# A change to a kernel

A Trainium2 kernel in raw Bass. Each change is traced through the code before it is run; then its result is given, and at the end why.

## The inputs

From the reference program:

~~~python
D_MODEL = 2048
BATCH = 1
SEQ = 256
DEPTH = 1
CHUNK = 64
HEAD_DIM = 128
N_MIX_HEADS = D_MODEL // HEAD_DIM
SB_HEADS = N_MIX_HEADS // 2
RET_HEADS = N_MIX_HEADS - SB_HEADS
SB_WIDTH = SB_HEADS * HEAD_DIM
RET_WIDTH = RET_HEADS * HEAD_DIM
MIX_WIDTH = SB_WIDTH + RET_WIDTH
IN_WIDTH = 3 * SB_WIDTH + 4 * RET_WIDTH
Q_BLOCK = 128
ROPE_THETA = 10000.0
PEER_HEADS = 8
PEER_KEYS = 128
PEER_EXPERTS = PEER_KEYS * PEER_KEYS
PEER_KEY_DIM = 256
PEER_HALF = PEER_KEY_DIM // 2
PEER_TOPK = 16
PEER_TOKEN_BLOCK = 128
LN_EPS = 1e-5
NORM_EPS = 1e-6
DEEPNORM_ALPHA = (2.0 * DEPTH) ** 0.25
DEEPNORM_BETA = (8.0 * DEPTH) ** -0.25
kernel_name = 'hybrid_sb_retention_peer_block'
_drawn_inputs = setup_inputs
def setup_inputs(seed: int = 0) -> dict:
    key = jax.random.key(seed)
    ks = jax.random.split(key, 14)
    f32 = jnp.float32
    def nrm(k, shape, scale):
        return scale * jax.random.normal(k, shape, f32)
    return {
        'x': jax.random.normal(ks[0], (BATCH, SEQ, D_MODEL), f32),
        'w_in': nrm(ks[1], (DEPTH, D_MODEL, IN_WIDTH), D_MODEL ** -0.5),
        'sb_norm_w': 1.0 + nrm(ks[2], (DEPTH, SB_WIDTH), 0.02),
        'ret_norm_w': 1.0 + nrm(ks[3], (DEPTH, RET_WIDTH), 0.02),
        'w_out': nrm(ks[4], (DEPTH, MIX_WIDTH, D_MODEL), DEEPNORM_BETA * MIX_WIDTH ** -0.5),
        'ln1_w': 1.0 + nrm(ks[5], (DEPTH, D_MODEL), 0.02),
        'ln1_b': nrm(ks[6], (DEPTH, D_MODEL), 0.02),
        'w_pq': nrm(ks[7], (DEPTH, D_MODEL, PEER_HEADS * PEER_KEY_DIM), D_MODEL ** -0.5),
        'sub_keys': nrm(ks[8], (DEPTH, PEER_HEADS, 2, PEER_KEYS, PEER_HALF), PEER_HALF ** -0.5),
        'expert_u': nrm(ks[9], (DEPTH, PEER_EXPERTS, D_MODEL), D_MODEL ** -0.5),
        'expert_v': nrm(ks[10], (DEPTH, PEER_EXPERTS, D_MODEL), DEEPNORM_BETA),
        'ln2_w': 1.0 + nrm(ks[11], (DEPTH, D_MODEL), 0.02),
        'ln2_b': nrm(ks[12], (DEPTH, D_MODEL), 0.02),
    }
def setup_inputs(seed=0):
    import zlib
    import numpy as np
    out = dict(_drawn_inputs(seed))
    spreads = {}
    factors = {'ret_norm_w': 3.145, 'ln2_w': 8.46, 'ln2_b': 8.457, 'sb_norm_w': 2.842}
    for name, (base, spread) in spreads.items():
        noise = np.random.default_rng([zlib.crc32(name.encode()), seed]).standard_normal(out[name].shape)
        drawn = base * np.exp(spread * noise) if base else spread * noise
        out[name] = __import__('jax').numpy.asarray(drawn.astype(out[name].dtype))
    for name, factor in factors.items():
        out[name] = (out[name] * factor).astype(out[name].dtype)
    return out
~~~

## The kernel

This version passes the check below. Parts that the changes do not touch are left out, as marked.

~~~python
from contextlib import ExitStack
import numpy as np
import concourse.bass as bass
from concourse import mybir
P = 128
SEQ, D = 256, 2048
TB = SEQ // P
KT = D // P
HD = 128
SBH, RTH = 8, 8
INW = 3 * SBH * HD + 4 * RTH * HD
CHUNK = 64
PH, PKEYS, TOPK = 8, 128, 16
SETS = 2 * PH
EXPERTS = PKEYS * PKEYS
NT = EXPERTS // P
COLS = 512
ALPHA = 2.0 ** 0.25
LN_EPS, NORM_EPS = 1e-5, 1e-6
SCALE = HD ** -0.5
BIG = 1e30
LOWEST = -3.4e38
G_IN, G_OUT, G_PQ = INW // COLS, D // COLS, D // COLS
Q_OUT = G_IN * KT
Q_PQ = Q_OUT + G_OUT * KT
Q_U = Q_PQ + G_PQ * KT
Q_V = Q_U + NT * 4
RAWS, SPLITS = 4, 4
PAIRS = NT // 2
PAIRS_A = 18
SOFT = TB * PH // 2
TABLE_PIECES, PIECE = 3, 1536
SB_AT = 4
RT_AT = SB_AT + SBH
AT_TURN, AT_Z, AT_SUMS, AT_VALUES = 2, 4, 9, 13
ROUND = TB * TOPK
GATE_SLOTS = 3
ZEROS = 24
PACKED = TOPK // 2
FULL, PART = 0, 1
HB = P // 2
# ... lines 42 to 48 stand in the diff
FIRST_STEP = 2
APPLIED_AHEAD = 48
AT_MIX0, AT_MIX1, AT_X1 = 24, 11, 3
HALF = KT // 2
HELD = 4
HELD_AT = NT - HELD
END_LOADS = 40
SHIFTS, RSTDS = 0, 4
ROWS = 4
DMA1, DMA4 = 16, 16 * ROWS
X1_OUT = 16 * TB * 2 * ROWS
X1_IN = 16 * 3
F_X, F_MIX, F_X1, F_Q = 0, 8, 16, 24
EARLY = 6
KEY_BANK = (0, 1, 6, 7)
AT_Q, AT_SCORE, AT_Q_OUT = 3, 6, 8
Q_RANK = Q_PQ + KT + 8
SCORED = (11, 12, 27, 28, 43, 44)
STAGED = (12, 13, 17, 22, 28, 30, 34, 39, 45)
KEPT = (17, 22, 26, 30, 34, 39, 44)
def layer_kernel(nc, x, w_in, sb_norm_w, ret_norm_w, w_out, ln1_w, ln1_b, w_pq, sub_keys,
                 expert_u, expert_v, ln2_w, ln2_b, tables, small_tables, out):
    f32, f32r, u32 = mybir.dt.float32, mybir.dt.float32r, mybir.dt.uint32
    ACT, ALU, AX = mybir.ActivationFunctionType, mybir.AluOpType, mybir.AxisListType
    ctx = ExitStack()
    with ctx:
        base = 16640
        def at(name, shape, dt, offset):
            return nc.alloc_sbuf_tensor_at(name, [P, *shape], dt, offset=offset)
        A_HI, A_LO = base, base + 16384
        RAW, SPL = base + 32768, base + 49152
        KEEP = base + 65536
        W0 = KEEP + 15872
        act_both = at("act_both", [KT, 2, SEQ], f32r, A_HI)
        act_hi, act_lo = act_both[:, :, 0, :], act_both[:, :, 1, :]
        raw = at("raw", [RAWS, 2, COLS], f32, RAW)
        split_hi = at("split_hi", [SPLITS, COLS], f32r, SPL)
        split_lo = at("split_lo", [SPLITS, COLS], f32r, SPL + 8192)
# ... lines 87 to 92 left out
        gates = [at(f"gates{i}", [2, DENSE], f32, KEEP + (1024, 2560, 13312)[i]) for i in range(GATE_SLOTS)]
        picked = at("picked", [3, HB], u32, KEEP + 14848)
        picked_gate = at("picked_gate", [HB], f32, KEEP + 15616)
        picked_act = at("picked_act", [HB], f32, KEEP + 12544)
        picked_w = at("picked_w", [HB], f32, KEEP + 12288)
        halves = at("halves", [4, SEQ], f32, KEEP + 9216)
        zeros = at("zeros", [4, SEQ], f32, KEEP + 9216)
        wsplit = at("wsplit", [4, WCOLS], f32r, KEEP + 5120)
        wexp = at("wexp", [NT, DENSE], f32, W0)
# ... lines 102 to 104 left out
        x_nat = at("x_nat", [TB, D], f32, W0 + 57344)
        mixed = at("mixed", [TB, D], f32, W0 + 73728)
        x1_cols = at("x1_cols", [TB, D], f32, W0 + 73728)
        cst = at("cst", [4608], f32, W0 + 90112)
        norm_w = at("norm_w", [D], f32, W0 + 108544)
# ... lines 110 to 115 left out
        bn_sb = at("bn_sb", [TB, SBH * 6], f32, W0 + 127744)
        moments_sb = at("moments_sb", [TB, SBH, 2], f32, W0 + 128128)
        ln_w = at("ln_w", [D], f32, W0)
        ln_b = at("ln_b", [D], f32, W0 + 8192)
        held_hi = at("held_hi", [HALF, COLS], f32r, W0 + 16384)
        held_lo = at("held_lo", [HALF, COLS], f32r, W0 + 32768)
        q_nat = at("q_nat", [TB, D], f32, W0 + 16384)
        q_t = at("q_t", [KT, SEQ], f32, W0 + 32768)
        u_cols = at("u_cols", [RAWS, 2, COLS], f32, W0 + 57344)
        keys_t = at("keys_t", [SETS, PKEYS], f32, W0 + 49152)
        keys_nat = at("keys_nat", [SETS, HD], f32, W0 + 90112)
        scores = at("scores", [TB, SETS, PKEYS], f32, W0 + 98304)
        T0 = W0 + 114688
        idx_f = at("idx_f", [TB * PH, 2, TOPK], f32, T0 + 2048)
        best = at("best", [TB * PH, TOPK], f32, T0 + 4096)
        pos_u = at("pos_u", [TB * PH, TOPK], u32, T0 + 5120)
        pos_i = at("pos_i", [2, TB * PH, TOPK], u32, T0 + 8192)
        cand = at("cand", [TOPK, TOPK], f32, T0 + 10240)
        top_v = at("top_v", [2, TOPK], f32, T0 + 11264)
        rest = at("rest", [256], f32, T0 + 11392)
        gsum = at("gsum", [2, TB * PH], f32, T0 + 14464)
        head_s = at("head_s", [2, 2, PKEYS], f32, W0 + 90112)
        head_i = at("head_i", [2, 2, TOPK], u32, W0 + 92160)
# ... lines 139 to 145 stand in the diff
        ln2w = at("ln2w", [D], f32, W0)
        ln2b = at("ln2b", [D], f32, W0 + 8192)
        x1_back = at("x1_back", [TB, D], f32, W0 + 16384)
# ... lines 149 to 155 stand in the diff
        x1_dram = nc.dram_tensor("x1_dram", (P, TB, D), f32, kind="Internal").ap()
        x1_rows = x1_dram.rearrange("p b (h r c q) -> p b h r c q", h=2, r=ROWS, c=8)
        gate_dram = nc.dram_tensor("gate_dram", (P * NT * DENSE, 1), f32, kind="Internal").ap()
        gate_tiles = gate_dram.rearrange("(p n t) a -> p n (t a)", p=P, n=NT)
        act_dram = nc.dram_tensor("act_dram", (P * NT * HB, 1), f32, kind="Internal").ap()
        gate_runs = gate_dram.rearrange("(p m) a -> p (m a)", p=P)
        act_tiles = act_dram.rearrange("(p n t) a -> p n (t a)", p=P, n=NT)
        ident, iota = small[:, 0, :], small[:, 1, :]
        cos_t = cst[:, 0:256].rearrange("p (b d) -> p b d", b=TB)
        sin_t = cst[:, 256:512].rearrange("p (b d) -> p b d", b=TB)
        decay = cst[:, 512:3584].rearrange("p (h q) -> p h q", h=RTH)
        tri = cst[:, 3584:3712]
        ones = cst[:, 3712:3840]
        causal = cst[:, 3840:4224]
        masked = cst[:, 4224:4608]
        def sem(name):
            return ctx.enter_context(nc.semaphore(name))
        raw_ready = [sem(f"raw_ready{i}") for i in range(RAWS)]
        hi_ready = sem("hi_ready")
        lo_ready = sem("lo_ready")
        split_free = sem("split_free")
        acc_free = sem("acc_free")
        turned = sem("turned")
# ... lines 179 to 206 left out
        applied = sem("applied")
        ranked, set_staged, set_kept = sem("ranked"), sem("set_staged"), sem("set_kept")
        carried = sem("carried")
        w_hi, w_lo = sem("w_hi"), sem("w_lo")
# ... lines 211 to 219 left out
        row_in = [sem(f"row_in{i}") for i in range(ROW_SLOTS)]
# ... lines 221 to 253 left out
        def turned_at(half, pair):
            return pair * RAWS + (half + 1)
        block = ctx.enter_context(nc.Block())
        @block.sync
        def _(sp):
# ... lines 259 to 312 left out
            sp.dma_start(norm_w[:, SBH * HD:D], ret_norm_w.partition_broadcast(P)).then_inc(norms_in, 16)
# ... lines 314 to 352 left out
            with sp.Fori(1, PAIRS) as i:
                u_pair(i)
            for k in range(RAWS):
                sp.wait_ge(dve_turned, turned_at(k, PAIRS - 1))
# ... lines 357 to 363 left out
            sp.wait_ge(w_lo, 32)
# ... lines 365 to 371 left out
            sp.dma_start(x1_back[HB:P, PART, :], x1_dram[0:HB, PART, :]).then_inc(x1_in, 16)
            sp.dma_start(x1_back[0:HB, PART, :], x1_dram[HB:P, PART, :]).then_inc(x1_in, 16)
            v_pairs(END_LOADS + 9, HELD_AT // 2)
            for n in range(2 * HELD):
                sp.wait_ge(v_lo_ready, HELD_AT * 2 + n + 1 - RAWS)
                v_unit(HELD_AT + n % HELD, n // HELD, n % HELD)
            sp.wait_ge(row_used, STEPS)
            sp.dma_start(row_half[0:HB, :], row_sum[HB:P, :]).then_inc(half_moved, 16)
            for q in range(4):
                sp.wait_ge(low_out, q + 1)
                sp.dma_start(low_moved[HB:P, q, :], low_part[0:HB, q, :]).then_inc(low_in[q], 16)
            quarters = out.rearrange("a (b p) (q d) -> (a p) b q d", p=P, d=COLS)
            for b, q, ready, count in ((PART, 0, y_ready, 1), (PART, 1, y_ready, 2), (PART, 2, y_last, 1),
# ... lines 385 to 388 left out
                if b == PART:
                    sp.dma_start(quarters[0:HB, b, q, :], part[HB:P, :]).then_inc(y_stored, 16)
                    sp.dma_start(quarters[HB:P, b, q, :], part[0:HB, :]).then_inc(y_stored, 16)
# ... lines 392 to 395 left out
        def _(pe):
            pe.sem_inc(split_free, SPLITS)
            def turn(fill, sources):
                if fill >= 4:
                    pe.wait_ge(turn_done, fill - 3)
                for i, s in enumerate(sources):
                    last = nc.tensor.transpose(ps[:, 4 + fill % 4, i * P:(i + 1) * P], s, ident)
                last.then_inc(turned, 1)
# ... lines 404 to 406 left out
            def three(acc, l_hi, l_lo, r_hi, r_lo, first, last):
                nc.tensor.matmul(acc, l_hi, r_hi, start=first, stop=False)
                nc.tensor.matmul(acc, l_hi, r_lo, start=False, stop=False)
                return nc.tensor.matmul(acc, l_lo, r_hi, start=False, stop=last)
            def dense(g, parity, after=None):
                pe.wait_ge(acc_free, g + 1)
                for k in range(KT):
                    pe.wait_ge(lo_ready, g * KT + (k + 1))
                    for b in range(TB):
                        c = slice(b * P, (b + 1) * P)
                        last = three(ps[:, 2 * parity + b, :], act_hi[:, k, c], act_lo[:, k, c],
                                     split_hi[:, k % SPLITS, :], split_lo[:, k % SPLITS, :], k == 0, k == KT - 1)
                    last.then_inc(split_free, 1)
# ... lines 420 to 433 left out
            def sb_head(it):
                def after(k):
                    if k == AT_TURN:
                        pe.wait_ge(staged, it + 1)
                        pe.wait_ge(qk_out, it)
                        for n in range(4):
                            last = nc.tensor.transpose(ps[:, 4, n * P:(n + 1) * P], stage[:, n // 2, n % 2, :], ident)
                        last.then_inc(qk_turned, 1)
# ... lines 442 to 471 left out
            def turn_qk(it):
                pe.wait_ge(qk_out, SBH)
                pe.wait_ge(q_out, it)
                for n in range(4):
                    last = nc.tensor.transpose(ps[:, 4, n * P:(n + 1) * P], proj[:, n % 2, rt_cols(it, n // 2)], ident)
                last.then_inc(qk_turned, 1)
# ... lines 478 to 513 left out
            def out_half(pair, kind, after=None, groups=2):
                for s in range(groups):
                    if kind == 0:
                        pe.wait_ge(acc_free, G_IN + 2 * pair + s + 1)
                    for kk in range(HALF):
                        k, n = kind * HALF + kk, s * HALF + kk
                        pe.wait_ge(lo_ready, Q_OUT + (2 * pair + kind) * 2 * HALF + n + 1)
                        for b in range(TB):
                            c = slice(b * P, (b + 1) * P)
                            last = three(ps[:, 2 * s + b, :], act_hi[:, k, c], act_lo[:, k, c],
                                         split_hi[:, n % SPLITS, :], split_lo[:, n % SPLITS, :], k == 0, k == KT - 1)
                        last.then_inc(split_free, 1)
# ... lines 526 to 536 left out
            for b in range(TB):
                for kk in range(HALF):
# ... lines 539 to 541 left out
                    last = three(ps[:, 2 + b, :], act_hi[:, HALF + kk, c], act_lo[:, HALF + kk, c],
                                 held_hi[:, kk, :], held_lo[:, kk, :], False, kk == HALF - 1)
                    if b == 0:
                        last.then_inc(split_free, 1)
            last.then_inc(out_done, 1)
            def turn_keys(f):
                for i in range(4):
                    last = nc.tensor.transpose(ps[:, KEY_BANK[f], i * P:(i + 1) * P], keys_nat[:, 4 * f + i, :], ident)
                last.then_inc(keys_turned, 1)
# ... lines 551 to 575 left out
            def turn_q(j):
# ... lines 577 to 580 left out
                for i in range(4):
                    col = (n * 4 + i) * P
                    last = nc.tensor.transpose(ps[:, 4 + b, i * P:(i + 1) * P], q_nat[:, b, col:col + P], ident)
                last.then_inc(turned, 1)
            def score(j):
# ... lines 586 to 589 left out
                for i in range(4):
                    last = nc.tensor.matmul(ps[:, 6 + b, i * P:(i + 1) * P], q_t[:, n * 4 + i, b * P:(b + 1) * P],
                                            keys_t[:, n * 4 + i, :], start=True, stop=True)
                last.then_inc(sc_ready, 1)
# ... lines 594 to 609 left out
            def score_pair(pair, after=None, parity=0):
# ... lines 611 to 620 left out
                for n in range(4):
# ... lines 622 to 628 left out
                    for q in two:
                        pe.wait_ge(lo_ready, pair * 8 + (Q_U + q + 1))
                        for i in range(4):
                            last = narrow(first + t, q, i)
                        if q % 4 == 3:
                            last = wide(first + t, q, 3)
                        last.then_inc(split_free, 1)
# ... lines 636 to 639 left out
            with pe.Fori(1, PAIRS // 2) as i:
                for s in range(2):
                    score_pair(i * 2 + s, parity=s)
            def value_product(w, q, r_hi, r_lo, b, first, last):
                acc = ps[:, b * 4 + q, :]
                if b == FULL:
                    return three(acc, w[:, HI0:HI0 + P], w[:, LO0:LO0 + P], r_hi, r_lo, first, last)
                both = w[:, LOD:LOD + P]
                nc.tensor.matmul(acc, both, r_hi, start=first, stop=False)
                return nc.tensor.matmul(acc, both, r_lo, start=False, stop=last)
            def value_tile(j, t, first=False):
                pe.wait_ge(w_lo, j + 1)
                for unit in range(2):
                    slot = (2 * t + unit) % UNITS
                    pe.wait_ge(v_lo_ready, j * 2 + (unit + 1))
                    for q in (2 * unit, 2 * unit + 1):
                        if first:
                            pe.wait_ge(score_free, NT + q - 1)
                        cols = slice(q % 2 * COLS, q % 2 * COLS + COLS)
                        for b in range(TB):
                            last = value_product(wsplit[:, t, :], q, v_hi[:, slot, cols], v_lo[:, slot, cols], b,
                                                 first, False)
                    last.then_inc(v_free, 1)
            for t in range(4):
                value_tile(t, t, t == 0)
            with pe.Fori(1, HELD_AT // 4) as i:
# ... lines 666 to 675 stand in the diff
                        if t == HELD - 1:
                            last.then_inc(low_ready, 1)
            for q in range(4):
                for t in range(HELD):
                    last = held_product(FULL, t, q, t == HELD - 1)
                last.then_inc(values_ready, 1)
        @block.scalar
        def _(act):
            chain = Chain(act, a_chain)
            act.sem_inc(acc_free, 2)
            def split(n, q, by_rows=False, tiles_held=0):
                if q % 2 == 0 and by_rows:
                    act.wait_ge(raw_ready[q // 2], PQ_RAW + (n - Q_PQ) // 8 * DMA4 + DMA4)
                elif q % 2 == 0:
                    act.wait_ge(raw_ready[q // 2], n * (DMA1 // 8) + DMA1)
                act.wait_ge(split_free, n + (q + 1 - tiles_held))
                nc.scalar.activation(split_hi[:, q % SPLITS, :], raw[:, q // 2, q % 2, :], ACT.Copy
                                     ).then_inc(hi_ready, 1)
            def dense_group(g, parity, evacuate, after=None, by_rows=False):
                for q in range(4, 20):
                    n = g * KT + q // 8 * 8
                    split(n, q % 8, by_rows=by_rows and n >= Q_PQ)
                    if after:
# ... lines 699 to 701 left out
            def mixed_hi(kind, f):
                act.wait_ge(turned, F_MIX + 4 * kind + f + 1)
                k = kind * HALF + f % 2 * 4
                nc.scalar.activation(act_hi[:, k:k + 4, f // 2 * P:(f // 2 + 1) * P],
                                     ps[:, 4 + f, :].rearrange("p (k t) -> p k t", k=4), ACT.Copy
                                     ).then_inc(turn_hi, 1)
            def turned_hi(first, begin=0, end=8):
                for f in range(first + begin, first + end):
                    act.wait_ge(turned, f + 1)
                    fb, k = fill_place(f - first)
                    nc.scalar.activation(act_hi[:, k:k + 4, fb * P:(fb + 1) * P],
                                         ps[:, 4 + f % 4, :].rearrange("p (k t) -> p k t", k=4), ACT.Copy
# ... lines 714 to 717 left out
            def to_proj(stride, first):
                def evacuate(g, parity):
                    act.wait_ge(split_free, g * KT + (KT + SPLITS))
                    nc.scalar.activation(proj[:, :, bass.ds(g * (stride * COLS) + first * COLS, COLS)],
                                         ps[:, 2 * parity:2 * parity + 2, :], ACT.Copy).then_inc(acc_free, 1)
# ... lines 723 to 726 left out
            def sb_head(it):
                def after(q):
                    if q == AT_TURN + 4:
                        act.wait_ge(qk_turned, it + 1)
                        act.wait_ge(z_ready, it)
                        nc.scalar.activation(qk_t[:, 0, :, :].rearrange("p a t -> p (a t)"), ps[:, 4, :], ACT.Copy
# ... lines 733 to 747 left out
                    if q == AT_VALUES + 4:
                        act.wait_ge(o_ready, it + 1)
                        nc.scalar.activation(mixed[:, :, bass.ds(it * HD, HD)],
                                             ps[:, 7, 0:256].rearrange("p (b d) -> p b d", b=TB), ACT.Copy
# ... lines 752 to 760 left out
            def qk_to_sbuf(it):
                act.wait_ge(qk_turned, SBH + it + 1)
                act.wait_ge(z_ready, max(SBH, SBH + it - 1))
                nc.scalar.activation(qk_t[:, it % 2, :, :].rearrange("p a t -> p (a t)"), ps[:, 4, :], ACT.Copy
                                     ).then_inc(q_out, 1)
            def result_out(it):
                act.wait_ge(o_ready, SBH + it + 1)
                nc.scalar.activation(mixed[:, :, (SBH + it) * HD:(SBH + it + 1) * HD],
                                     ps[:, 7, 0:256].rearrange("p (b d) -> p b d", b=TB), ACT.Copy
# ... lines 770 to 797 left out
            for n in range(HALF):
                if n % 2 == 0:
                    act.wait_ge(raw_ready[n // 2], Q_PQ // 8 * DMA1)
                nc.scalar.activation(held_hi[:, n, :], raw[:, n // 2, n % 2, :], ACT.Copy).then_inc(hi_ready, 1)
# ... lines 802 to 805 left out
            for f in range(4):
                act.wait_ge(keys_turned, f + 1)
                nc.scalar.activation(keys_t[:, 4 * f:4 * f + 4, :].rearrange("p s k -> p (s k)"), ps[:, KEY_BANK[f], :],
                                     ACT.Copy).then_inc(keys_out, 1)
# ... lines 810 to 813 left out
            def to_q(g, parity):
                n = g - G_IN - G_OUT
                act.wait_ge(split_free, g * KT + KT + SPLITS)
                nc.scalar.activation(q_nat[:, :, n * COLS:(n + 1) * COLS], ps[:, 2 * parity:2 * parity + 2, :],
                                     ACT.Copy).then_inc(acc_free, 1)
# ... lines 819 to 822 left out
            def stage_set(h, s):
# ... lines 824 to 826 left out
                nc.scalar.activation(head_s[:, s, :, :], sc3[:, bass.ds(h * 2 + s * SETS, 2), :], ACT.Copy
                                     ).then_inc(set_staged, 1)
            def keep_set(h, s):
                n = h + s * PH
                act.wait_ge(ranked, h * 2 + (s + 1))
                nc.scalar.activation(idx_f[:, bass.ds(n, 1), :, :].rearrange("p a c k -> p (a c) k"), head_i[:, s, :, :],
                                     ACT.Copy)
                nc.scalar.activation(best[:, bass.ds(n, 1), :].rearrange("p a k -> p (a k)"), head_b[:, s, :], ACT.Copy)
                nc.scalar.activation(pos_u[:, bass.ds(n, 1), :].rearrange("p a k -> p (a k)"), head_p[:, s, :],
                                     ACT.Copy).then_inc(set_kept, 1)
            def score_out(j):
                b, n = j % 2, j // 2
                act.wait_ge(sc_ready, j + 1)
                nc.scalar.activation(scores[:, b, n * 4:n * 4 + 4, :].rearrange("p s k -> p (s k)"), ps[:, 6 + b, :],
                                     ACT.Copy).then_inc(sc_out, 1)
            def query_out(j):
                b, n = j % 2, j // 2
                act.wait_ge(turned, F_Q + j + 1)
                nc.scalar.activation(q_t[:, n * 4:n * 4 + 4, b * P:(b + 1) * P],
                                     ps[:, 4 + b, :].rearrange("p (k t) -> p k t", k=4), ACT.Copy
# ... lines 847 to 864 left out
            def split_u(pair, q, part_a):
# ... lines 866 to 868 left out
                nc.scalar.activation(split_hi[:, q % SPLITS, :], src, ACT.Copy).then_inc(hi_ready, 1)
            def second_half_out(pair, t, parity):
# ... lines 871 to 874 left out
                nc.scalar.activation(halves[:, bank, :], ps[:, bank, SEQ:2 * SEQ], ACT.Copy).then_inc(half_out, 1)
            def gelu(pair, t, bank):
                act.wait_ge(score_free, pair * 2 + (t + 3))
                row = wexp[:, bass.ds(pair * 2 + t, 1), :].rearrange("p a t -> p (a t)")
                own = halves[:, bank, DENSE:SEQ]
                nc.scalar.activation(own, own, ACT.Gelu).then_inc(own_gelu, 1)
                nc.scalar.activation(row, halves[:, bank, 0:DENSE], ACT.Gelu).then_inc(gelu_done, 1)
            def store_act(pair, t, bank):
# ... lines 883 to 885 left out
                nc.scalar.dma_start(act_tiles[:, bass.ds(n, 1), :].rearrange("p a t -> p (a t)"),
                                    halves[:, bank, DENSE:SEQ]).then_inc(act_out[bank], 16)
# ... lines 888 to 940 left out
            with act.Fori(PAIRS_A // 2, PAIRS // 2 - 1) as i:
                for s in range(2):
                    u_pair(i * 2 + s, False, False, s)
            u_pair(PAIRS - 2, False, False, 0)
            for q in range(4, 8):
                split_u(PAIRS - 1, q, False)
                if q == 6:
                    gelu(PAIRS - 1, -2, 0)
                if q == 7:
                    store_act(PAIRS - 1, -2, 0)
            second_half_out(PAIRS - 1, 0, 1)
            def split_w(pair):
                slot, j = pair % 2 * 2, 2 * pair
                act.wait_ge(applied, pair + 1)
                if pair == 1:
                    for bank in range(4):
                        act.wait_ge(act_out[bank], 16 + 8 * PAIRS)
                    act.wait_ge(score_free, NT + 2)
                if pair >= 2:
                    act.wait_ge(v_free, 4 * pair - 4)
                nc.scalar.activation(wsplit[:, slot:slot + 2, HID:HID + HB], wexp[:, j:j + 2, P:DENSE], ACT.Copy)
                nc.scalar.activation(wsplit[:, slot:slot + 2, HI0:HI0 + DENSE], wexp[:, j:j + 2, 0:DENSE], ACT.Copy
                                     ).then_inc(w_hi, 2)
            def split_v(unit):
                slot = unit % UNITS
                act.wait_ge(v_raw[slot], unit // RAWS * 16 + 16)
                if unit >= UNITS:
                    act.wait_ge(v_free, unit - UNITS + 1)
                nc.scalar.activation(v_hi[:, slot, :], raw[:, slot, :, :].rearrange("p a b -> p (a b)"), ACT.Copy
                                     ).then_inc(v_hi_ready, 1)
            split_w(0)
            gelu(PAIRS - 1, -1, 1)
            split_v(0)
            store_act(PAIRS - 1, -1, 1)
            gelu(PAIRS - 1, 0, 2)
            split_v(1)
            store_act(PAIRS - 1, 0, 2)
            second_half_out(PAIRS - 1, 1, 1)
            split_v(2)
            gelu(PAIRS - 1, 1, 3)
            split_v(3)
            store_act(PAIRS - 1, 1, 3)
            for pair in range(1, HELD_AT // 2):
# ... lines 984 to 997 stand in the diff
                                     ).then_inc(last_scaled, 1)
            def low_to_sbuf(q):
                act.wait_ge(low_ready, q + 1)
                nc.scalar.activation(low_part[0:HB, q, :], ps[0:HB, 4 * PART + q, :], ACT.Copy, scale=1.0 / ALPHA
                                     ).then_inc(low_out, 1)
            def own_to_psum(q):
                act.wait_ge(low_out, q + 1)
                nc.scalar.activation(ps[0:HB, 4 * PART + q, :], row_sum[0:HB, q * COLS:(q + 1) * COLS], ACT.Copy
                                     ).then_inc(own_rows, 1)
            act.wait_ge(row_used, STEPS)
            for q in range(2):
                low_to_sbuf(q)
            act.wait_ge(own_summed, 1)
            for q in range(2):
                own_to_psum(q)
            for q in range(2, 4):
                low_to_sbuf(q)
            for q in range(2, 4):
                own_to_psum(q)
            act.wait_ge(shift_ready, SHIFTS + 1)
            scaled(PART, 2)
            scaled(PART, 3)
            act.wait_ge(shift_ready, SHIFTS + 2)
            scaled(FULL, 3)
        @block.vector
        def _(dve):
            chain = Chain(dve, v_chain)
            vec = nc.vector
            def split(n, q):
                dve.wait_ge(hi_ready, n + (q + 1))
                vec.tensor_tensor(split_lo[:, q % SPLITS, :], raw[:, q // 2, q % 2, :],
                                  split_hi[:, q % SPLITS, :].bitcast(f32), ALU.subtract).then_inc(lo_ready, 1)
# ... lines 1030 to 1034 left out
            def turned_lo(first, order, begin=0, end=8):
                for f in range(first + begin, first + end):
                    dve.wait_ge(turn_hi, order * 8 + f - first + 1)
                    fb, k = fill_place(f - first)
                    vec.tensor_tensor(act_lo[:, k:k + 4, fb * P:(fb + 1) * P],
                                      ps[:, 4 + f % 4, :].rearrange("p (k t) -> p k t", k=4),
                                      act_hi[:, k:k + 4, fb * P:(fb + 1) * P].bitcast(f32), ALU.subtract
# ... lines 1042 to 1047 left out
            def sb_head(it):
                def after(q):
                    if q == AT_Z + 4:
                        dve.wait_ge(soft_abs, it + 1)
                        vec.tensor_tensor(z_sb[:, :], ps[:, 5, 0:384], masked, ALU.subtract).then_inc(z_masked, 1)
# ... lines 1053 to 1060 left out
                    if q == AT_SUMS + 4:
                        dve.wait_ge(c_ready, it + 1)
                        vec.tensor_tensor(soft_p[:, :], z_sb[:, :], ps[:, 6, 0:384], ALU.subtract).then_inc(la_ready, 1)
# ... lines 1064 to 1114 left out
            def norm_step(step):
                b, part = (step // 4, step % 4) if step < TB * 4 else (step - TB * 4, 4)
                if part < 4:
                    if step == 0:
                        dve.wait_ge(rstd_ready, 2)
                    for it in (2 * part, 2 * part + 1):
                        r = RSTD + RTH * b + it
                        chain.add(vec.tensor_scalar(m4[:, b, SBH + it, :], m4[:, b, SBH + it, :],
                                                    moments[:, b, it, 0:1], stats[:, r:r + 1],
                                                    ALU.subtract, ALU.mult))
                else:
                    dve.wait_ge(v_chain, chain.n)
                    dve.wait_ge(gate_weighted, b + 1)
                    ret = slice(SBH * HD, D)
                    vec.tensor_tensor(mixed[:, b, ret], mixed[:, b, ret], proj[:, b, INW - RTH * HD:INW], ALU.mult
                                      ).then_inc(mixed_ready, 1)
            def mixed_lo(kind, f):
# ... lines 1132 to 1134 left out
                vec.tensor_tensor(act_lo[:, k:k + 4, f // 2 * P:(f // 2 + 1) * P],
                                  ps[:, 4 + f, :].rearrange("p (k t) -> p k t", k=4), part.bitcast(f32),
                                  ALU.subtract).then_inc(turn_done, 1)
# ... lines 1138 to 1189 left out
            for n in range(HALF):
                dve.wait_ge(hi_ready, Q_PQ - HALF + n + 1)
                vec.tensor_tensor(held_lo[:, n, :], raw[:, n // 2, n % 2, :], held_hi[:, n, :].bitcast(f32), ALU.subtract
# ... lines 1193 to 1201 left out
            def center(n, c0, c1):
                blk, cols = n % 2, slice(n // 2 * 1024, n // 2 * 1024 + 1024)
                part = x_piece(x_nat, n).rearrange(runs, r=ROWS)[:, :, 32 * c0:32 * c1]
                chain.add(vec.scalar_tensor_tensor(out=part, in0=part, scalar=stats[:, MEAN + 2 * blk:MEAN + 2 * blk + 1],
                                                   in1=ln_w[:, cols].rearrange(runs, r=ROWS)[:, :, 32 * c0:32 * c1],
                                                   op0=ALU.subtract, op1=ALU.mult))
            def to_columns(n, c0, c1):
                blk, cols = n % 2, slice(n // 2 * 1024, n // 2 * 1024 + 1024)
                dve.wait_ge(v_chain, chain.n)
                for r in range(ROWS):
                    some = slice(256 * r + 32 * c0, 256 * r + 32 * c1)
                    last = vec.scalar_tensor_tensor(out=strided(x_piece(x1_cols, n))[:, r, c0:c1, :],
# ... lines 1214 to 1217 left out
                last.then_inc(x1_ready, 1)
# ... lines 1219 to 1250 left out
            def split_u(pair, q):
                dve.wait_ge(hi_ready, pair * 8 + (Q_U + q + 1))
                vec.tensor_tensor(split_lo[:, q % SPLITS, :], ps[:, 4 + q % 4, :],
                                  split_hi[:, q % SPLITS, :].bitcast(f32), ALU.subtract).then_inc(lo_ready, 1)
# ... lines 1255 to 1358 left out
            def softmax_start():
# ... lines 1360 to 1363 left out
                chain.add(vec.tensor_scalar(stats[:, PLACE:PLACE + 1], stats[:, TOKEN:TOKEN + 1], float(HB), None, ALU.subtract))
                chain.step(vec.tensor_copy(gsum[:, 0, :], best[:, :, 0]))
                vec.tensor_tensor(best[:, :, :], best[:, :, :], gsum[:, 0, :].unsqueeze(2)
                                  .to_broadcast([P, TB * PH, TOPK]), ALU.subtract).then_inc(best_ready, 1)
# ... lines 1368 to 1420 left out
            def places_out():
                chain.add(vec.scalar_tensor_tensor(out=places_f[HB:P, 0, :], in0=pick_n[HB:P, 0, PART, :], scalar=float(P),
                                                   in1=pick_n[HB:P, 1, PART, :], op0=ALU.mult, op1=ALU.add))
                chain.step(vec.scalar_tensor_tensor(out=places_f[HB:P, 2, :], in0=pick_n[HB:P, 0, PART, :], scalar=float(HB),
                                                    in1=stats[HB:P, PLACE:PLACE + 1].to_broadcast([HB, P]),
                                                    op0=ALU.mult, op1=ALU.add))
                for b in range(TB):
                    chain.add(vec.scalar_tensor_tensor(
                        out=pick_n[:, 0, b, :], in0=pick_n[:, 0, b, :], scalar=float(DENSE),
                        in1=stats[:, TOKEN + b:TOKEN + b + 1].to_broadcast([P, P]), op0=ALU.mult, op1=ALU.add))
                chain.step(vec.scalar_tensor_tensor(out=places_f[HB:P, 2, :], in0=pick_n[HB:P, 1, PART, :],
                                                    scalar=float(NT * HB), in1=places_f[HB:P, 2, :],
                                                    op0=ALU.mult, op1=ALU.add))
                chain.step(vec.scalar_tensor_tensor(out=pick_n[:, 1, :, :], in0=pick_n[:, 1, :, :], scalar=float(NT * DENSE),
                                                    in1=pick_n[:, 0, :, :], op0=ALU.mult, op1=ALU.add))
                chain.add(vec.tensor_scalar(places_f[HB:P, 1, :], places_f[HB:P, 0, :], 2.0, 1.0, ALU.mult, ALU.add))
                dve.wait_ge(v_chain, chain.n)
                chain.step(vec.tensor_scalar(places_f[HB:P, 0, :], places_f[HB:P, 0, :], 2.0, None, ALU.mult))
                vec.tensor_copy(places_u[HB:P, :, :], places_f[HB:P, :, :]).then_inc(places_ready, 1)
# ... lines 1440 to 1454 left out
            with dve.Fori(PAIRS_A // 2, PAIRS // 2 - 1) as i:
                for s in range(2):
                    u_pair(i * 2 + s, s)
            u_pair(PAIRS - 2, 0)
            split_turn(PAIRS - 1, 1, 2, False)
            split_turn(PAIRS - 1, 1, 3, False)
            add_halves(PAIRS - 1, 0, 2)
            def split_w(pair):
                slot, j = pair % 2 * 2, 2 * pair
                dve.wait_ge(w_hi, 2 * pair + 2)
                vec.tensor_tensor(wsplit[:, slot:slot + 2, LO0:LO0 + DENSE], wexp[:, j:j + 2, :],
                                  wsplit[:, slot:slot + 2, HI0:HI0 + DENSE].bitcast(f32), ALU.subtract).then_inc(w_lo, 2)
            def split_v(unit):
                slot = unit % UNITS
                dve.wait_ge(v_hi_ready, unit + 1)
                vec.tensor_tensor(v_lo[:, slot, :], raw[:, slot, :, :].rearrange("p a b -> p (a b)"),
                                  v_hi[:, slot, :].bitcast(f32), ALU.subtract).then_inc(v_lo_ready, 1)
            def add_row(j):
                dve.wait_ge(row_in[j % ROW_SLOTS], 32 * (j // ROW_SLOTS + 1))
                dve.wait_ge(weight_ready, j // W_GROUP + 1)
                row, weight = rows[j % ROW_SLOTS][:, :], picked_w[:, j:j + 1]
                if j == 0:
                    vec.tensor_scalar(row_sum[:, :], row, weight, None, ALU.mult).then_inc(row_used, 1)
                else:
                    dve.wait_ge(row_used, j)
                    vec.scalar_tensor_tensor(out=row_sum[:, :], in0=row, scalar=weight, in1=row_sum[:, :],
                                             op0=ALU.mult, op1=ALU.add).then_inc(row_used, 1)
            split_w(0)
            for unit in range(3):
                split_v(unit)
            add_halves(PAIRS - 1, 1, 3)
            split_v(3)
            done = 0
            for pair in range(1, HELD_AT // 2):
                split_w(pair)
                for n in range(4):
                    split_v(4 * pair + n)
                    if (n == 1 or n == 3 and pair % 12 == 8) and pair > FIRST_STEP and done < STEPS:
# ... lines 1493 to 1507 stand in the diff
                    dve.wait_ge(low_added, q + 1)
                else:
                    dve.wait_ge(values_ready, q + 1)
                acc = ps[:, 4 * b + q, :]
                chain.step(vec.scalar_tensor_tensor(out=acc, in0=x1_back[:, b, q * COLS:(q + 1) * COLS], scalar=ALPHA,
                                                    in1=acc, op0=ALU.mult, op1=ALU.add))
                at_q = BN + 24 * b + 6 * q
                chain.add(vec.bn_stats(stats[:, at_q:at_q + 6], acc))
            def end_var(b):
                dve.wait_ge(v_chain, chain.n)
                chain.step(vec.bn_aggr(stats[:, MEAN + 2 * b:MEAN + 2 * b + 2], stats[:, BN + 24 * b:BN + 24 * b + 24]))
                vec.tensor_scalar(stats[:, VAR + b:VAR + b + 1], stats[:, MEAN + 2 * b + 1:MEAN + 2 * b + 2], LN_EPS, None,
                                  ALU.add).then_inc(var_ready, 1)
            def end_shift(b):
                dve.wait_ge(rstd_ready, RSTDS + (1 if b == PART else 2))
                mean = MEAN + 2 * b
                vec.scalar_tensor_tensor(out=stats[:, SHIFT + b:SHIFT + b + 1], in0=stats[:, mean:mean + 1], scalar=-1.0,
                                         in1=stats[:, RSTD + b:RSTD + b + 1], op0=ALU.mult, op1=ALU.mult
                                         ).then_inc(shift_ready, 1)
            def end_norm(b, q):
                acc, cols = ps[:, 4 * b + q, :], slice(q * COLS, (q + 1) * COLS)
                chain.step(vec.scalar_tensor_tensor(out=acc, in0=acc, scalar=stats[:, MEAN + 2 * b:MEAN + 2 * b + 1],
                                                    in1=ln2w[:, cols], op0=ALU.subtract, op1=ALU.mult))
# ... lines 1531 to 1548 left out
        def _(pool):
# ... lines 1550 to 1561 left out
            rot = mixed[:, :, SBH * HD:D].rearrange("p a (h d) -> p a h d", h=RTH)
            def in_tile(g, k):
                pool.wait_ge(lo_ready, g * KT + k)
            def rotary(kind, b, g):
                first_col = (3 * SBH + kind * RTH) * HD
                half = HD // 2
                xs = proj[:, b, first_col:first_col + RTH * HD].rearrange("p (h d) -> p h d", h=RTH)
                in_tile(g, 3)
                chain.add(eng.tensor_tensor(rot[:, 1, :, 0:half], xs[:, :, half:HD],
                                            sin_t[:, b:b + 1, 0:half].to_broadcast([P, RTH, half]), ALU.mult))
                in_tile(g, 6)
                chain.add(eng.tensor_tensor(rot[:, 1, :, half:HD], xs[:, :, 0:half],
                                            sin_t[:, b:b + 1, half:HD].to_broadcast([P, RTH, half]), ALU.mult))
# ... lines 1575 to 1601 left out
            for n in range(6):
# ... lines 1603 to 1606 left out
                if n == 1:
                    pool.wait_ge(norms_in, 32)
                    for b in range(TB):
# ... lines 1610 to 1613 left out
                        eng.tensor_tensor(proj[:, b, cols], proj[:, b, cols], norm_w[:, SBH * HD:D], ALU.mult
                                          ).then_inc(gate_weighted, 1)
                if n == 3:
                    def split_lo_u(pair, q):
                        pool.wait_ge(hi_ready, pair * 8 + (Q_U + q + 1))
                        eng.tensor_tensor(split_lo[:, q % SPLITS, :], u_cols[:, q // 2, q % 2, :],
                                          split_hi[:, q % SPLITS, :].bitcast(f32), ALU.subtract).then_inc(lo_ready, 1)
                    pool.wait_ge(lo_ready, Q_RANK)
                    with pool.Fori(Q_RANK // 8, Q_U // 8) as i:
                        for q in range(8):
                            pool.wait_ge(hi_ready, i * 8 + (q + 1))
                            eng.tensor_tensor(split_lo[:, q % SPLITS, :], raw[:, q // 2, q % 2, :],
                                              split_hi[:, q % SPLITS, :].bitcast(f32), ALU.subtract).then_inc(lo_ready, 1)
# ... lines 1627 to 1640 left out
                    for half in range(2):
                        to, cols = slice(half * HB, half * HB + HB), slice(half * HB, half * HB + HB)
                        eng.dma_start(picked_gate[to, :], pick_n[HB:P, 2, PART, cols]).then_inc(picked_in, 16)
                        eng.dma_start(picked[to, :, :], places_u[HB:P, :, cols]).then_inc(picked_in, 16)
                    by_head = places[:, PART, :].rearrange("p (h k) -> p h k", h=PH)
                    eng.dma_start(by_head[HB:P, :, 0:PACKED], by_head[0:HB, :, PACKED:TOPK]).then_inc(packed_in, 16)
                    pool.wait_ge(picked_in, 64)
                    by_head = pick_n[:, 2, PART, :].rearrange("p (h k) -> p h k", h=PH)
                    eng.dma_start(by_head[HB:P, :, 0:PACKED], by_head[0:HB, :, PACKED:TOPK]).then_inc(packed_in, 16)
# ... lines 1650 to 1662 left out
                    def apply_gates(pair):
# ... lines 1664 to 1666 left out
                        part = wexp[:, 2 * pair:2 * pair + 2, :]
                        eng.tensor_tensor(part, part, gates[slot][:, :, :], ALU.mult).then_inc(applied, 1)
                        pool.wait_ge(applied, pair + 1)
                        if pair + GATE_SLOTS < PAIRS:
                            load_gates(pair + GATE_SLOTS)
                    def load_row(j):
                        if j >= ROW_SLOTS:
                            pool.wait_ge(row_used, j - ROW_SLOTS + 1)
                        for h in range(2):
                            eng.indirect_dma_start(rows[j % ROW_SLOTS][:, h * UNIT:h * UNIT + UNIT], None, v_halves,
                                                   bass.IndirectOffsetOnAxis(ap=picked[:, h, j:j + 1], axis=0)
                                                   ).then_inc(row_in[j % ROW_SLOTS], 16)
                    def load_acts(k):
                        for j in range(k * W_GROUP, (k + 1) * W_GROUP):
                            eng.indirect_dma_start(picked_act[:, j:j + 1], None, act_dram,
                                                   bass.IndirectOffsetOnAxis(ap=picked[:, 2, j:j + 1], axis=0)
                                                   ).then_inc(act_in[k % 2], 16)
                    def weigh(k):
                        part = slice(k * W_GROUP, (k + 1) * W_GROUP)
                        pool.wait_ge(act_in[k % 2], 16 * W_GROUP * (k // 2 + 1))
                        eng.tensor_tensor(picked_w[:, part], picked_act[:, part], picked_gate[:, part], ALU.mult
                                          ).then_inc(weight_ready, 1)
                    for slot in range(GATE_SLOTS):
                        load_gates(slot)
                    for pair in range(APPLIED_AHEAD):
                        apply_gates(pair)
                    pool.wait_ge(v_free, 1)
                    for j in range(2):
                        load_row(j)
                    for bank in range(4):
                        pool.wait_ge(act_out[bank], 16 + 8 * PAIRS)
                    for k in range(2):
                        load_acts(k)
                    for j in range(2, ROW_SLOTS):
                        load_row(j)
                    weigh(0)
                    pair = APPLIED_AHEAD
                    for k in range(1, W_GROUPS):
                        weigh(k)
                        if k + 1 < W_GROUPS:
                            load_acts(k + 1)
                        for j in range(k * W_GROUP, (k + 1) * W_GROUP):
                            load_row(j)
                            if pair < PAIRS:
                                apply_gates(pair)
                                pair += 1
                    pool.wait_ge(half_moved, 16)
                    eng.tensor_tensor(row_sum[0:HB, :], row_sum[0:HB, :], row_half[0:HB, :], ALU.add).then_inc(own_summed, 1)
                    pool.wait_ge(x1_in, X1_IN)
                    for q in range(4):
                        part = x1_back[HB:P, PART, q * COLS:(q + 1) * COLS]
                        pool.wait_ge(low_in[q], 16)
                        eng.tensor_tensor(part, part, low_moved[HB:P, q, :], ALU.add).then_inc(low_added, 1)
                if n == RSTDS:
                    end_affine(PART, 2, 0)
                    end_affine(PART, 3, 1)
            end_affine(FULL, 3, 2)
def constant_tables():
    inv = 10000.0 ** (-np.arange(0, HD, 2, dtype=np.float32) / HD)
    ang = np.arange(SEQ, dtype=np.float32)[:, None] * inv.astype(np.float32)[None, :]
    ang = np.concatenate([ang, ang], -1).astype(np.float32)
    cos, sin = np.cos(ang), np.sin(ang)
    sin[:, :HD // 2] *= -1
    by_block = lambda a: a.reshape(TB, P, HD).transpose(1, 0, 2).reshape(P, TB * HD)
    log_g = np.log1p(-(2.0 ** (-5.0 - np.arange(RTH, dtype=np.float64))))
    j, i = np.arange(P)[:, None], np.arange(SEQ)[None, :]
    seen = (i // CHUNK) >= (j // CHUNK)
    dist = np.abs(i - j)
# ... lines 1735 to 1744 left out
def kernel(**inputs):
# ... lines 1746 to 1754 left out
    args.append(nc.dram_tensor("out_y", (1, SEQ, D), mybir.dt.float32, kind="ExternalOutput").ap())
# ... lines 1756 to 1758 left out
~~~

## The check

Each version is built for the chip and then run in the instruction-level simulator with its race detector on. The run must end, and the outputs must be finite and agree with the reference within bounds. A version can fail by a data race, a semaphore race, a deadlock, NaN or inf, wrong values, a read of memory that it has not written, or a refusal by the build. The simulator fills memory that was never written with NaN and refuses most reads of bytes that still belong to an earlier tile.

## Change 1, to the kernel above

~~~diff
--- before.py
+++ after.py
@@ -42,7 +42,7 @@
 DENSE = P + HB
 HI0, LO0, LOD, HID, WCOLS = 0, DENSE, DENSE + P, 2 * DENSE, 2 * DENSE + HB
 STEPS = HB
-ROW_SLOTS = 4
+ROW_SLOTS = 5
 UNIT, UNITS = 2 * COLS, 4
 W_GROUP = 4
 W_GROUPS = STEPS // W_GROUP
@@ -139,7 +139,7 @@
         head_b = at("head_b", [2, TOPK], f32, W0 + 92416)
         head_p = at("head_p", [2, TOPK], u32, W0 + 92544)
         row_sum = at("row_sum", [D], f32, A_HI)
-        rows = [at(f"rows{i}", [D], f32, (A_HI + 8192, A_HI + 16384, A_HI + 24576, SPL)[i]) for i in range(ROW_SLOTS)]
+        rows = [at(f"rows{i}", [D], f32, (A_HI + 8192, A_HI + 16384, A_HI + 24576, SPL, SPL + 8192)[i]) for i in range(ROW_SLOTS)]
         row_half = at("row_half", [D], f32, A_HI + 16384)
         low_part = at("low_part", [4, COLS], f32, A_HI + 24576)
         low_moved = at("low_moved", [4, COLS], f32, A_HI + 8192)
@@ -149,7 +149,6 @@
         y_out = at("y_out", [TB, D], f32, W0 + 98304)
         end_hi = at("end_hi", [HELD, 4, COLS], f32r, W0 + 32768)
         end_lo = at("end_lo", [HELD, 4, COLS], f32r, W0 + 65536)
-        wend = at("wend", [HELD, WCOLS], f32r, SPL + 8192)
         places_f = at("places_f", [3, P], f32, T0)
         places_u = at("places_u", [3, P], u32, T0 + 1536)
         ps = ctx.enter_context(nc.psum_tensor("ps", [P, 8, COLS], f32))
@@ -666,10 +665,10 @@
                 for t in range(4):
                     value_tile(i * 4 + t, t)
             def held_product(b, t, q, last):
-                return value_product(wend[:, t, :], q, end_hi[:, t, q, :], end_lo[:, t, q, :], b, False, last)
-            pe.wait_ge(w_lo, NT)
+                return value_product(wsplit[:, t, :], q, end_hi[:, t, q, :], end_lo[:, t, q, :], b, False, last)
             for half in range(2):
                 for t in range(HELD):
+                    pe.wait_ge(w_lo, HELD_AT + t + 1)
                     for q in (2 * half, 2 * half + 1):
                         pe.wait_ge(v_lo_ready, HELD_AT * 2 + half * HELD + t + 1)
                         last = held_product(PART, t, q, t == HELD - 1)
@@ -984,14 +983,14 @@
                 split_w(pair)
                 for n in range(4):
                     split_v(4 * pair + n)
-            act.wait_ge(applied, PAIRS)
-            nc.scalar.activation(wend[:, :, HID:HID + HB], wexp[:, HELD_AT:NT, P:DENSE], ACT.Copy)
-            nc.scalar.activation(wend[:, :, HI0:HI0 + DENSE], wexp[:, HELD_AT:NT, 0:DENSE], ACT.Copy).then_inc(w_hi, HELD)
+            split_w(PAIRS - 2)
             for half in range(2):
                 for t in range(HELD):
                     act.wait_ge(v_raw[t], (HELD_AT // 2 + half + 1) * 16)
                     nc.scalar.activation(end_hi[:, t, 2 * half:2 * half + 2, :], raw[:, t, :, :], ACT.Copy
                                          ).then_inc(v_hi_ready, 1)
+                    if half == 0 and t == 1:
+                        split_w(PAIRS - 1)
             def scaled(b, q):
                 nc.scalar.activation(y_out[:, b, q * COLS:(q + 1) * COLS], ps[:, 4 * b + q, :], ACT.Identity,
                                      scale=stats[:, RSTD + b:RSTD + b + 1], bias=stats[:, SHIFT + b:SHIFT + b + 1]
@@ -1493,15 +1492,15 @@
                         add_row(done)
                         done += 1
             assert done == STEPS, done
-            dve.wait_ge(w_hi, NT)
-            vec.tensor_tensor(wend[:, :, LO0:LO0 + DENSE], wexp[:, HELD_AT:NT, :],
-                              wend[:, :, HI0:HI0 + DENSE].bitcast(f32), ALU.subtract).then_inc(w_lo, HELD)
+            split_w(PAIRS - 2)
             for half in range(2):
                 for t in range(HELD):
                     dve.wait_ge(v_hi_ready, HELD_AT * 2 + half * HELD + t + 1)
                     vec.tensor_tensor(end_lo[:, t, 2 * half:2 * half + 2, :], raw[:, t, :, :],
                                       end_hi[:, t, 2 * half:2 * half + 2, :].bitcast(f32), ALU.subtract
                                       ).then_inc(v_lo_ready, 1)
+                    if half == 0 and t == 1:
+                        split_w(PAIRS - 1)
             def summed(b, q):
                 if b == PART:
                     dve.wait_ge(own_rows, q + 1)
~~~

### Trace

1. Hunks in diff order.
 - `ROW_SLOTS` goes from 4 to 5: it sizes `rows` and the `row_in` semaphores, the modulus in `load_row` and `add_row`, and the range of the prefetch loop.
 - `rows` gains a fifth buffer at `SPL + 8192`, 8192 bytes.
 - `wend`, at `SPL + 8192`, is removed.
 - PE: `held_product` reads `wsplit[:, t, :]`; `pe.wait_ge(w_lo, NT)` becomes a wait per tile.
 - ACT: the two `wend` copies become `split_w(PAIRS - 2)` and `split_w(PAIRS - 1)`, the second inside the `end_hi` loop.
 - DVE: the `wend` subtraction becomes the matching two `split_w` calls.

2. Space for the fifth row. `split_lo` is at `SPL + 8192` with 4 * 512 * 4 = 8192 bytes, ending at `SPL + 16384` = base + 65536 = `KEEP`. The fifth row takes exactly that span and does not reach `KEEP`. Could a row gather land on live `split_lo`? Before the first row load the pool executes `pool.wait_ge(v_free, 1)`, and the PE raises `v_free` from `value_tile`, issued after all its scoring matmuls. The Trainium skill says matmuls start and complete in program order, so the scoring reads of `split_lo` are over, and their `lo_ready` waits cover its writes. Closed by the `v_free` wait.

3. `wsplit` slots for the held tiles. PAIRS = 64, HELD_AT = 124. `split_w(62)`: slot 0, j = 124, waits `applied` >= 63 and `v_free` >= 244. `split_w(63)`: slot 2, j = 126, waits `applied` >= 64 and `v_free` >= 248. The PE raises `v_free` twice per tile, so 244 means tiles 0 to 121 are finished, including pair 60 (tiles 120, 121), the last user of slots 0 and 1. 248 means tiles 122 and 123, the last users of slots 2 and 3, are finished. Held tile t = 0..3 is in slot t, with the same `WCOLS` layout as `wend`. The reuse is ordered by `act.wait_ge(v_free, 4 * pair - 4)`.

4. `w_hi` and `w_lo` counts. Each `split_w` adds 2. After pair 61 both are 124; pair 62 makes 126 and pair 63 makes 128. The DVE waits `w_hi` >= 126 and 128. The PE waits `w_lo` >= 125, 126, 127, 128 for t = 0..3, and needs 126 or 128 in effect. DVE alone raises `w_lo`, so the thresholds agree.

5. Can the placement inside the loops deadlock? ACT and DVE both do t = 0, 1 of half 0, then pair 63. ACT needs `v_free` 248, which the PE reaches from tile 123, ahead of any held product; the DVE splits for units up to 247 precede its `split_w(62)`. PE waits for t = 2 only after that. For the raw data, SP waits at `v_lo_ready` 245 and up, which units 244 onward supply. No cycle.

6. `wexp` now stays live longer: can `end_hi` or `end_lo` overwrite tiles 126 and 127 before `split_w(63)` reads them? A tile is 192 * 4 = 768 bytes, so tile 126 starts at W0 + 96768 and the array ends at W0 + 98304. `end_hi` spans W0 + 32768 to W0 + 65536. `end_lo` t = 3 half 0 ends at W0 + 65536 + 24576 + 4096 = W0 + 94208; half 1 t = 3 covers 94208 to 98304. Only that last write touches tiles 124 to 127, and DVE issues it after its own `split_w(63)`, which waited `w_hi` 128 after ACT's reads. It also waits for ACT's later `v_hi_ready`. Closed.

7. The row loader with ROW_SLOTS = 5. The pool runs:
 `for j in range(2): load_row(j)`, giving rows 0, 1;
 `for j in range(2, ROW_SLOTS): load_row(j)`, giving rows 2, 3, 4;
 `weigh(0)`;
 then `for k in range(1, W_GROUPS)` with `for j in range(k * W_GROUP, (k + 1) * W_GROUP): load_row(j)`.
 W_GROUP is still 4, so the first trip, k = 1, has j = 4, 5, 6, 7. Is row 4 loaded twice? Yes. Previously the prefetch ended at row 3 and the main loop started at 4; now both contain j = 4.

8. Does anything order the two loads? `if j >= ROW_SLOTS: pool.wait_ge(row_used, j - ROW_SLOTS + 1)` is 4 >= 5, false, for both calls. Between them stand `weigh(0)`, `weigh(1)` and `load_acts(2)`. The two weighs wait on `act_in[0]` and `act_in[1]`, raised by gathers issued before rows 2 to 4; their completion says nothing of row 4's. `load_acts(2)` only issues gathers. No wait on `row_in[4]` stands on the pool. Thus two pairs of indirect DMAs write `rows[4][:, 0:1024]` and `rows[4][:, 1024:2048]` with nothing between. Could the shared queue order them? The Trainium skill's DMA page states that two DMAs through one engine or queue are not ordered in their writes; only the completion semaphore orders them. It is a write-write race, though both carry the same data.

9. The reader. `add_row(4)` waits `row_in[4]` >= 32 * (4 // 5 + 1) = 32. Four DMAs can contribute up to 64, so 32 can be met by a mixture of increments, and the second load may still be writing while DVE reads `rows[4]`. That is a write-read race and also an ambiguous semaphore wait.

10. Later trips. j = 9 uses slot 4: the pool waits `row_used` >= 5, then gathers; `add_row(9)` waits `row_in[4]` >= 64, which the duplicate of row 4 already supplies. Row 9 can be read before it has landed, and the surplus 32 persists through j = 14, 19, and so on to 59. j = 63 uses slot 3, whose counts are right. Slots 0 to 3 are sound: j = 5 waits `row_used` >= 1 and goes to slot 0.

11. The tail buffers `row_half`, `low_part` and `low_moved` overlie rows 1, 2 and 0, and are first written after `row_used` reaches STEPS. The pool's applied count needs only row loads up to j = 19, so ACT's `applied` wait is met.

12. Weighing: the `wsplit` reuse holds. The fault is the duplicated `load_row(4)`. Met first is the second gather into `rows[4]` while the first is unordered with it, at the pool's k = 1 trip, before any DVE wait on `row_in[4]` must resolve. The ambiguous wait in `add_row(4)` follows, as a semaphore race, and stale rows from j = 9 come after. The forecast is a data race on `rows[4]`, with a semaphore race on `row_in[4]` as the nearest alternative.

Verdict before the run: it fails with a data race (chance of passing: 4 in 100).

### Result

The version failed with a data race.

~~~text
RaceCondition: Single-core race (core 0)
WRITE(rows4_113) without proper synchronization with prior op WRITE(rows4_113) that updates row_in4 to 16, but this WRITE only waited on row_in4 >= 0. Both are SDMA packets (numbered per (queue, engine) ring, over the whole run, in the order their producers registered them): prior is packets on SWDGE queue 0 (qPoolDynamic) engines 0,1,2,3,4,5,6,7,8,9,10,11,12,13,14,15 (#265 on engine 0); current is packets on SWDGE queue 0 (qPoolDynamic) engines 0,1,2,3,4,5,6,7,8,9,10,11,12,13,14,15 (#271 on engine 0): same ring (engine 0), but no packet from #265 up to (not including) #271 carries DMB or WB,  [cut]
Prior Instruction I-11480 :  PL DMACopy out=[dt.float32@rows4_113_set:[[2048, 128], [1, 1024]]] in=[dt.float32@in_expert_v_set:[[1024, 32768], [1, 1024]], dt.uint32@picked_62_set+4:[[192, 128], [1, 1]], R[Pool_last_index_11478]] queue=qPoolDynamic mode=Copy oob_is_err=True cce_op=AluOpType.bypass single_packet=False ant_dge_precooked=False  update:S[row_in4]+=16
Current Instruction I-11502 :  PL DMACopy out=[dt.float32@rows4_113_set:[[2048, 128], [1, 1024]]] in=[dt.float32@in_expert_v_set:[[1024, 32768], [1, 1024]], dt.uint32@picked_62_set+4:[[192, 128], [1, 1]], R[Pool_last_index_11500]] queue=qPoolDynamic mode=Copy oob_is_err=True cce_op=AluOpType.bypass single_packet=False ant_dge_precooked=False  update:S[row_in4]+=16
~~~

## Trying a fix

Steps 7 and 8 found it: I-11480 is likely row 4's first gather, issued by the prefetch, and I-11502 its repeat at k = 1, both into rows4_113 with row_in4 awaited only at >= 0. The prefetch must stop where group 1 begins, at W_GROUP.

~~~diff
--- before.py
+++ after.py
@@ -1697,5 +1697,5 @@
                     for k in range(2):
                         load_acts(k)
-                    for j in range(2, ROW_SLOTS):
+                    for j in range(2, W_GROUP):
                         load_row(j)
                     weigh(0)
~~~

Rows 0 to 3 are then loaded before the loop and rows 4 to 63 once each inside it, so `row_in` rises by 32 per row and matches `add_row`. Row 9 still waits for `row_used` >= 5 before reusing slot 4. The five buffers and the `wsplit` reuse stay. The remaining risk is a fault the first message hid: a left-out use of the fifth row's bytes, or of the `wexp` bytes now read later. Chance of passing: 88 in 100.

The patched version passed the check.

The run confirms the count: with the prefetch ending at `W_GROUP`, each row is gathered once, and no hidden fault shows in the simulator; the patched version was not run on a chip. This cures the fault and keeps five slots. It gives up issuing row 4 before `weigh(0)`; skipping `j < ROW_SLOTS` in the main loop would keep that. Both instructions in the message take their index from `picked_62_set+4`, which is `picked[:, 0, 4:5]`, so both are the first half of row 4 and the "likely" is settled.

## Why change 1 failed

The DMA page of the Trainium skill gives the rule that decides the case: a shared queue does not order two writes, while a wait for the first DMA's completion does.

In the original kernel `ROW_SLOTS` equalled `W_GROUP`, so the prefetch ended at row 3, and j = 4 waited for `row_used` >= 1.

On a chip the duplicate writes carry equal data, but the surplus could let `add_row(9)` sum a stale row (not run).

The trace in hindsight. Steps 7 and 8 decided it, and the result settles the doubt about queue order in step 8. Recounted: `v_free` 244 and 248 for pairs 62 and 63; tile 126 at 126 * 768 = 96768; `add_row(9)` waiting for 64. Step 2 rests partly on left-out scoring lines. The count faults of steps 9 and 10 were not reached by the failing run; the patched version lacks them, since each use of `row_in[4]` now adds exactly 32. The `wsplit` reuse of steps 3 to 6 stands unchanged in the patched version.

To carry over. When a ring's slot count changes, check that the prefetch loop's end and the steady loop's start still meet, especially where the steady loop's start comes from a different constant. An item loaded twice leaves a surplus in the slot's semaphore, and it races on its slot when no wait or explicit drain orders the second load after the first.
